# A change to a kernel

A Trainium2 kernel in raw Bass for eight cores. Each change is traced through the code before it is run; then its result is given, and at the end why.

## The inputs

From the reference program:

~~~python
D_MODEL = 1024
BATCH = 16
SEQ = 2048
DEPTH = 2
N_META = 16
HEAD_DIM = 64
N_Q_HEADS = D_MODEL // HEAD_DIM
N_KV_HEADS = N_Q_HEADS // 4
GQA_GROUP = N_Q_HEADS // N_KV_HEADS
WINDOW = 128
BLOCK = 128
POOL_WINDOWS = (2, 4, 8, 16)
N_POOL_GROUPS = len(POOL_WINDOWS)
POOL_GROUP_DIM = D_MODEL // N_POOL_GROUPS
D_FF = ((8 * D_MODEL // 3 + 255) // 256) * 256
N_MIXERS = 2
N_ATTN_LAYERS = (DEPTH + 1) // N_MIXERS
N_POOL_LAYERS = DEPTH // N_MIXERS
QKV_DIM = (N_Q_HEADS + 2 * N_KV_HEADS) * HEAD_DIM
RMS_EPS = 1e-6
NEG_INF = -1e30
kernel_name = 'hybrid_window_gqa_multiscale_pool_macaron'
def setup_inputs(seed: int = 0) -> dict:
    key = jax.random.key(seed)
    ks = jax.random.split(key, 16)
    nrm = jax.random.normal
    f32 = jnp.float32
    return {
        'x': nrm(ks[0], (BATCH, SEQ, D_MODEL), f32),
        'meta_tokens': nrm(ks[1], (N_META, D_MODEL), f32),
        'ffn_norm': 1.0 + 0.02 * nrm(ks[2], (DEPTH, 2, D_MODEL), f32),
        'w_gate_up': nrm(ks[3], (DEPTH, 2, D_MODEL, 2 * D_FF), f32) * D_MODEL ** -0.5,
        'w_down': nrm(ks[4], (DEPTH, 2, D_FF, D_MODEL), f32) * D_FF ** -0.5,
        'mixer_norm': 1.0 + 0.02 * nrm(ks[5], (DEPTH, D_MODEL), f32),
        'w_qkv': nrm(ks[6], (N_ATTN_LAYERS, D_MODEL, QKV_DIM), f32) * D_MODEL ** -0.5,
        'q_norm': 1.0 + 0.02 * nrm(ks[7], (N_ATTN_LAYERS, HEAD_DIM), f32),
        'k_norm': 1.0 + 0.02 * nrm(ks[8], (N_ATTN_LAYERS, HEAD_DIM), f32),
        'sink_logit': nrm(ks[9], (N_ATTN_LAYERS, N_Q_HEADS), f32),
        'w_o': nrm(ks[10], (N_ATTN_LAYERS, N_Q_HEADS * HEAD_DIM, D_MODEL), f32) * (N_Q_HEADS * HEAD_DIM) ** -0.5,
        'w_pool_in': nrm(ks[11], (N_POOL_LAYERS, D_MODEL, D_MODEL), f32) * D_MODEL ** -0.5,
        'w_pool_group': nrm(ks[12], (N_POOL_LAYERS, N_POOL_GROUPS, POOL_GROUP_DIM, POOL_GROUP_DIM), f32) * POOL_GROUP_DIM ** -0.5,
        'pool_scale': 1.0 + 0.02 * nrm(ks[13], (N_POOL_LAYERS, D_MODEL), f32),
        'w_pool_out': nrm(ks[14], (N_POOL_LAYERS, D_MODEL, D_MODEL), f32) * D_MODEL ** -0.5,
    }
~~~

## The kernel

This version passes the check below. Parts that the changes do not touch are left out, as marked.

~~~python
import numpy as np
from contextlib import ExitStack
import concourse.bass as bass
import concourse.mybir as mybir
from concourse.bass_utils import run_bass_kernel_spmd
F32 = mybir.dt.float32
BF16 = mybir.dt.bfloat16
AF = mybir.ActivationFunctionType
ALU = mybir.AluOpType
AX = mybir.AxisListType
D = 1024
SEQ = 2048
NM = 16
L = SEQ + NM
KC = 8
NJ = 22
EPS = 1e-6
MASKED = -1.0e7
SLOPES = [2.0 ** (-8.0 * (h + 1) / 16.0) for h in range(16)]
class Buf:
    __slots__ = ("name", "w", "prev", "r", "lo", "hi", "ov", "grp", "excl")
    def __init__(self, name, lo=None, hi=None, grp=None, excl=False):
        self.name = name
        self.excl = excl
        self.w = []
        self.prev = set()
        self.r = []
        self.grp = grp
        self.lo = lo
        self.hi = hi
        self.ov = []
class Op:
    __slots__ = ("idx", "eng", "thr", "fn", "dur", "deps", "sem", "inc", "nbytes", "val", "end", "done")
    def __init__(self, idx, eng, thr, fn, dur, deps, sem, inc, nbytes):
        self.idx = idx
        self.eng = eng
        self.thr = thr
        self.fn = fn
        self.dur = dur
# ... lines 40 to 46 left out
PRIO = {"C": 0, "MW": 1, "ML": 1, "MS": 2, "M": 3, "N": 4, "NL": 5, "R": 6, "S": 7, "W": 8, "F": 9}
SEMLAT = 0.15
class Rec:
    def __init__(self):
        self.ops = []
        self.bufs = []
        self.semkeys = []
    def buf(self, name, lo=None, size=None, grp=None, excl=False):
        b = Buf(name, lo, None if lo is None else lo + size, grp, excl)
        if lo is not None:
            for o in self.bufs:
                if o.lo < b.hi and b.lo < o.hi and (grp is None or o.grp != grp):
                    o.ov.append(b)
                    b.ov.append(o)
            self.bufs.append(b)
        return b
    def _add(self, eng, thr, fn, dur, reads, writes, sem, inc, nbytes, also):
        idx = len(self.ops)
        deps = set()
        for b in reads:
            deps.update(b.w)
            if b.excl:
                deps.update(r for r in b.r if self.ops[r].eng != eng)
        for b in writes:
            if also and b.w:
                deps.update(b.prev)
                deps.update(b.r)
                continue
            prev = set(b.w)
            prev.update(b.r)
            for o in b.ov:
                prev.update(o.w)
                prev.update(o.r)
            b.prev = prev
            deps.update(prev)
        op = Op(idx, eng, thr, fn, dur, deps, sem, inc, nbytes)
        self.ops.append(op)
        for b in reads:
            b.r.append(idx)
        for b in writes:
            if also and b.w:
                b.w.append(idx)
            else:
                b.w = [idx]
                b.r = []
        return op
    def op(self, eng, thr, fn, dur, reads=(), writes=(), also=False):
        return self._add(eng, thr, fn, dur, reads, writes, eng, 1, 0, also)
    def dma(self, eng, thr, semkey, items, nbytes, reads=(), writes=()):
        if semkey not in self.semkeys:
            self.semkeys.append(semkey)
        dur = (0.9 if eng == "pool" else 0.06) * len(items)
        return self._add(eng, thr, items, dur, reads, writes, semkey, 16 * len(items), nbytes, False)
    def place(self):
        ops = self.ops
        fifo = {}
        for o in ops:
            fifo.setdefault((o.eng, o.thr), []).append(o)
        pos = {k: 0 for k in fifo}
        free = {e: 0.0 for e in ("pe", "act", "dve", "pool", "sp")}
        dma_free = 0.0
        order = {e: [] for e in free}
        left = len(ops)
        cand = {}
        def start_of(k):
            i = pos[k]
            if i >= len(fifo[k]):
                return None
            o = fifo[k][i]
            t = 0.0
            for d in o.deps:
                p = ops[d]
                if not p.done:
                    return None
                e = p.end + (0.0 if p.eng == o.eng and p.eng == "pe" else SEMLAT)
                if e > t:
                    t = e
# ... lines 124 to 161 left out
    def emit(self, order, block, semobj, last):
# ... lines 163 to 183 left out
        def _(h):
            run("sp", h)
            for s, v in last.items():
                h.wait_ge(semobj[s], v)
        @block.tensor
        def _(h):
            run("pe", h)
        @block.scalar
        def _(h):
            run("act", h)
        @block.vector
        def _(h):
            run("dve", h)
        @block.gpsimd
        def _(h):
            run("pool", h)
def t_pe(*ns):
    return sum(n / 2400.0 + 0.003 for n in ns)
def t_dve(n):
    return 0.16 + n / 960.0
def t_act(n):
    return 0.2 + n / 1200.0
U0 = [(0, 400), (400, 384), (784, 256)]
U1 = [(1040, 512), (1552, 512)]
U0L = [(16, 512), (528, 512)]
def subtiles(tiles):
    t0 = tiles[0][0]
    n = sum(x for _, x in tiles)
    s = 208 if n == 1040 else 256
    return [(t0 + i, s) for i in range(0, n, s)]
def build_program(ffns=4):
    nc = bass.Bass("TRN2", target_bir_lowering=False)
    def din(name, shape):
        return nc.dram_tensor(name, list(shape), F32, kind="ExternalInput").ap()
# ... lines 218 to 233 left out
    outT = nc.dram_tensor("outT", [2, 128, KC, SEQ], F32, kind="ExternalOutput").ap()
    hd = [[nc.dram_tensor("h%d_%d" % (k, s), [128, KC, L], F32, kind="Internal").ap() for s in range(2)] for k in range(5)]
    qd = [nc.dram_tensor("q_%d" % s, [17, 128, D], BF16, kind="Internal").ap() for s in range(2)]
    R = Rec()
    with ExitStack() as st:
        ent = st.enter_context
        TOT = 212736
        sb = ent(nc.sbuf_tensor("sb", [128, TOT // 4], F32))
        ps = ent(nc.psum_tensor("ps", [128, 8, 512], F32))
        def carve(off, nbytes, dt=F32):
            a = sb[:, off // 4:(off + nbytes) // 4]
            return a.bitcast(BF16) if dt == BF16 else a
        class Area:
            def __init__(self, base):
                self.at = base
            def take(self, nbytes, dt=F32):
                off = self.at
                self.at += (nbytes + 31) // 32 * 32
                assert self.at <= TOT, (self.at, TOT)
                return off, carve(off, nbytes, dt)
        ar = Area(0)
        _, CST = ar.take(832)
        _, IDF = ar.take(512)
        _, IDB = ar.take(256, BF16)
        _, ONE = ar.take(256, BF16)
        gains = CST[:, 0:48].rearrange("p (g k) -> p g k", k=KC)
        slopeP = CST[:, 48:52]
        cbP = CST[:, 52:116].rearrange("p (g q) -> p g q", g=4)
        cvec = CST[:, 116:136]
        gq = CST[:, 136:137]
        gk = CST[:, 137:138]
        epsc = CST[:, 138:139]
        nhalf = CST[:, 139:140]
        invc = CST[:, 140:204].rearrange("p (g e) -> p g e", e=16)
        Bc = R.buf("cst")
        BPS = [R.buf("ps%d" % i, excl=True) for i in range(8)]
        XNo, XN = ar.take(KC * 1040 * 2, BF16)
        ACo, AC = ar.take(NJ * 1040 * 2, BF16)
        NW = 5
        Wt = [ar.take(5632, BF16) for _ in range(NW)]
        NR = 3
        Rt = [ar.take(4160) for _ in range(NR)]
        HNo, HN = ar.take(8192)
        NT = 3
        Tt = [ar.take(2048) for _ in range(NT)]
        SQo, SQ = ar.take(4096, BF16)
        _, RX = ar.take(1024)
        _, RY = ar.take(1024)
        BW = [R.buf("w%d" % i) for i in range(NW)]
        BR = [R.buf("r%d" % i) for i in range(NR)]
        BT = [R.buf("t%d" % i) for i in range(NT)]
        BHN, BSQ, BRX, BRY = R.buf("hn"), R.buf("sq"), R.buf("rx"), R.buf("ry")
        XNB = {}
        ACB = {}
        MIX = ar.at
        rot = {}
        def nxt(key, n):
            v = rot.get(key, 0)
            rot[key] = (v + 1) % n
            return v
        HB = {}
        def h_new(stage, s, t0, t1):
            e = (t0, t1, [R.buf("h") for _ in range(KC)])
            HB.setdefault((stage, s), []).append(e)
            return e[2]
        def h_bufs(stage, s, t0, t1, m=None):
            if stage < 0:
                return []
            out = []
            got = 0
            for a, b, bufs in HB[(stage, s)]:
                if a < t1 and t0 < b:
                    got += min(b, t1) - max(a, t0)
                    out += bufs if m is None else [bufs[m]]
            assert got == t1 - t0, (stage, s, t0, t1, got)
            return out
        def h_ap(stage, s, t0, t1):
            return xT[s, :, :, t0:t1] if stage < 0 else hd[stage][s][:, :, t0:t1]
        R.dma("sp", "C", "cst", [(CST, cst_d), (IDF, idn_d)], 150000, writes=[Bc])
        R.op("dve", "C", lambda h: h.memset(ONE, 1.0), 0.2, writes=[Bc])
        R.op("dve", "C", lambda h: h.tensor_copy(out=IDB, in_=IDF), 0.2, reads=[Bc], writes=[Bc])
        def ffn_unit(s, f, tiles, src, dst):
            t0 = tiles[0][0]
            nt = sum(n for _, n in tiles)
            subs = subtiles(tiles)
            XV = XN[:, 0:KC * nt].rearrange("p (k t) -> p k t", k=KC)
            AV = AC[:, 0:NJ * nt].rearrange("p (j t) -> p j t", j=NJ)
            kx = ("x", nt)
            if kx not in XNB:
                XNB[kx] = [R.buf("xn", XNo, KC * 1040 * 2, "xn%d" % nt) for _ in subs]
                ACB[kx] = [[R.buf("ac", ACo + 2 * (j * nt + a - t0), 2 * n, "ac%d" % nt) for a, n in tiles] for j in range(NJ)]
            bx = XNB[kx]
            for i, (a, n) in enumerate(subs):
                Hv = HN[:, 0:KC * n].rearrange("p (k t) -> p k t", k=KC)
                Sv = SQ[:, 0:KC * n].rearrange("p (k t) -> p k t", k=KC)
                R.dma("sp", "NL", "hn", [(Hv, h_ap(src, s, a, a + n))], 128 * KC * n * 4, reads=h_bufs(src, s, a, a + n), writes=[BHN])
                for q in range(2):
                    R.op("act", "N", lambda h, Hv=Hv, Sv=Sv, q=q: h.activation(out=Sv[:, 4 * q:4 * q + 4, :], in_=Hv[:, 4 * q:4 * q + 4, :], func=AF.Square),
                         t_act(4 * n), reads=[BHN], writes=[BSQ], also=q > 0)
                def mm(h, Sv=Sv, n=n):
                    for k in range(KC):
                        ins = h.matmul(ps[:, 3, :n], lhsT=ONE, rhs=Sv[:, k, :], start=(k == 0), stop=(k == KC - 1))
                    return ins
                R.op("pe", "N", mm, t_pe(*[n] * KC), reads=[BSQ, Bc], writes=[BPS[3]])
                R.op("act", "N", lambda h, n=n: h.activation(out=RX[:, :n], in_=ps[:, 3, :n], func=AF.Identity, scale=1.0 / D, bias=epsc),
                     t_act(n) + 0.1, reads=[BPS[3], Bc], writes=[BRX])
                R.op("pool", "N", lambda h, n=n: h.tensor_tensor(out=RY[:, :n], in0=RX[:, :n], in1=nhalf.to_broadcast([128, n]), op=ALU.pow),
                     0.5 + n * 0.01, reads=[BRX, Bc], writes=[BRY])
                for k in range(KC):
                    R.op("dve", "N", lambda h, k=k, a=a, n=n, Hv=Hv: h.scalar_tensor_tensor(
                        out=XV[:, k, a - t0:a - t0 + n], in0=Hv[:, k, :], scalar=gains[:, f, k:k + 1], in1=RY[:, :n], op0=ALU.mult, op1=ALU.mult),
                        t_dve(n), reads=[BHN, BRY, Bc], writes=[bx[i]], also=k > 0)
            def xbufs(a, n):
                return [bx[i] for i, (c, m) in enumerate(subs) if c < a + n and a < c + m]
            for j in range(NJ):
                w = nxt("w", NW)
                Wv = Wt[w][1][:, 0:2048].rearrange("p (g k c) -> p g k c", g=2, k=KC)
                R.dma("pool", "W", "w%d" % w, [(Wt[w][1][:, 0:2048], wgu[f, :, j, :])], 128 * 2048 * 4, writes=[BW[w]])
                for ti, (a, n) in enumerate(tiles):
                    pg = nxt("gu", 2)
                    for g in range(2):
                        def mm(h, g=g, pg=pg, a=a, n=n, Wv=Wv):
                            for k in range(KC):
                                ins = h.matmul(ps[:, 2 * pg + g, :n], lhsT=Wv[:, g, k, :], rhs=XV[:, k, a - t0:a - t0 + n], start=(k == 0), stop=(k == KC - 1))
                            return ins
                        R.op("pe", "F", mm, t_pe(*[n] * KC), reads=[BW[w]] + xbufs(a, n), writes=[BPS[2 * pg + g]])
                    t = nxt("t", NT)
                    T = Tt[t][1]
                    R.op("act", "F", lambda h, pg=pg, n=n, T=T: h.activation(out=T[:, :n], in_=ps[:, 2 * pg, :n], func=AF.Tanh, scale=0.5),
                         t_act(n), reads=[BPS[2 * pg]], writes=[BT[t]])
                    R.op("dve", "F", lambda h, pg=pg, n=n, T=T: h.scalar_tensor_tensor(out=T[:, :n], in0=T[:, :n], scalar=1.0, in1=ps[:, 2 * pg, :n], op0=ALU.add, op1=ALU.mult),
                         t_dve(n), reads=[BT[t], BPS[2 * pg]], writes=[BT[t]])
                    R.op("dve", "F", lambda h, pg=pg, n=n, T=T, j=j, a=a: h.tensor_tensor(out=AV[:, j, a - t0:a - t0 + n], in0=T[:, :n], in1=ps[:, 2 * pg + 1, :n], op=ALU.mult),
                         t_dve(n), reads=[BT[t], BPS[2 * pg + 1]], writes=[ACB[kx][j][ti]])
            hb = h_new(dst, s, t0, t0 + nt)
            for m in range(KC):
                w = nxt("w", NW)
                Wv = Wt[w][1][:, 0:2816].rearrange("p (j c) -> p j c", j=NJ)
                R.dma("pool", "W", "w%d" % w, [(Wt[w][1][:, 0:2816], wd[f, :, m, :])], 128 * 2816 * 4, writes=[BW[w]])
                r = nxt("r", NR)
                Rv = Rt[r][1][:, 0:nt]
                R.dma("sp", "R", "rl%d" % r, [(Rv, h_ap(src, s, t0, t0 + nt)[:, m, :])], 128 * nt * 4, reads=h_bufs(src, s, t0, t0 + nt, m), writes=[BR[r]])
                for ti, (a, n) in enumerate(tiles):
                    bk = nxt("dn", 3)
                    for half in range(2):
                        def mm(h, half=half, bk=bk, a=a, n=n, Wv=Wv):
                            for j in range(11 * half, 11 * half + 11):
                                ins = h.matmul(ps[:, bk, :n], lhsT=Wv[:, j, :], rhs=AV[:, j, a - t0:a - t0 + n], start=(j == 0), stop=(j == NJ - 1))
                            return ins
# ... lines 383 to 391 left out
        def mtake(area, name, nbytes, dt=F32):
            off, a = area.take(nbytes, dt)
            return a, R.buf(name, off, nbytes)
# ... lines 395 to 402 left out
        BK = [R.buf("K%d" % b, Ko, 4 * L, "K") for b in range(17)]
        BV = [R.buf("V%d" % b, Vo, 17 * 768, "V") for b in range(17)]
        aq = Area(QKV0)
        WQ, BWQ = mtake(aq, "wq", 16384, BF16)
        WQ = WQ.rearrange("p (k c) -> p k c", k=KC)
        WKV, BWKV = mtake(aq, "wkv", 8192, BF16)
        WKV = WKV.rearrange("p (k c) -> p k c", k=KC)
        HQ, BHQ = mtake(aq, "hq", KC * 272 * 4)
        SB = [mtake(aq, "sb%d" % i, 2048, BF16) for i in range(2)]
        XQ = [mtake(aq, "xq%d" % i, 2048, BF16) for i in range(2)]
        SF, BSF = mtake(aq, "sf", 2560, BF16)
        QN = [mtake(aq, "qn%d" % i, 2048, BF16) for i in range(2)]
        KN = [mtake(aq, "kn%d" % i, 1024) for i in range(2)]
        QS = [mtake(aq, "qs%d" % i, 2048, BF16) for i in range(2)]
        CX = [mtake(aq, "cx%d" % i, 128) for i in range(2)]
        CY = [mtake(aq, "cy%d" % i, 128) for i in range(2)]
        at = Area(QKV0)
        WO, BWO = mtake(at, "wo", 16384, BF16)
        WO = WO.rearrange("p (k c) -> p k c", k=KC)
        NABS, Btab = mtake(at, "nabs", 1536)
        NABS = NABS.rearrange("p (r a) -> p r a", r=3)
# ... lines 424 to 426 left out
        QT = [mtake(at, "qt%d" % i, 2048, BF16) for i in range(2)]
        TM = [mtake(at, "tm%d" % i, 6144) for i in range(2)]
        TMM, BTMM = mtake(at, "tmm", 2048)
        PT = [mtake(at, "pt%d" % i, 3072, BF16) for i in range(4)]
        PM = [mtake(at, "pm%d" % i, 1024, BF16) for i in range(2)]
        RD = [mtake(at, "rd%d" % i, 2048) for i in range(2)]
        OT, BOT = mtake(at, "ot", 8 * 272 * 2, BF16)
        RS = [mtake(at, "res%d" % i, 1088) for i in range(3)]
        BQD = [[R.buf("qd") for _ in range(17)] for _ in range(2)]
        def attention(s, first):
# ... lines 437 to 448 left out
            def load_h(a, n):
                Hv = HQ[:, 0:KC * n].rearrange("p (k t) -> p k t", k=KC)
                R.dma("sp", "ML", "hq", [(Hv, h_ap(src, s, a, a + n))], 128 * KC * n * 4, reads=h_bufs(src, s, a, a + n), writes=[BHQ])
                return Hv
            def part1(b):
# ... lines 454 to 463 left out
                xv = xq_[:, 0:KC * nk].rearrange("p (k t) -> p k t", k=KC)
                R.op("act", "M", lambda h: h.activation(out=sv, in_=Hb, func=AF.Square), t_act(8 * nk), reads=[BHQ], writes=[bsb])
                R.op("dve", "M", lambda h: h.tensor_tensor(out=xv, in0=Hb, in1=gains[:, 4, :].rearrange("p (k o) -> p k o", o=1).to_broadcast([128, KC, nk]), op=ALU.mult),
                     t_dve(8 * nk), reads=[BHQ, Bc], writes=[bxq])
                def mms(h):
                    for k in range(KC):
                        ins = h.matmul(ps[:nk, 7, 0:1], lhsT=sv[:, k, :], rhs=ONE[:, 0:1], start=(k == 0), stop=(k == KC - 1))
                    return ins
                R.op("pe", "M", mms, 0.5, reads=[bsb, Bc], writes=[BPS[7]])
                for bk, W_, bw, c0 in ((6, WKV, BWKV, 0), (4, WQ, BWQ, 0), (5, WQ, BWQ, 512)):
                    def mm(h, bk=bk, W_=W_, c0=c0):
                        for k in range(KC):
                            ins = h.matmul(ps[:nk, bk, :], lhsT=xv[:, k, :], rhs=W_[:, k, c0:c0 + 512], start=(k == 0), stop=(k == KC - 1))
                        return ins
                    R.op("pe", "M", mm, t_pe(*[512] * 8), reads=[bxq, bw], writes=[BPS[bk]])
                cx, bcx = CX[i]
                cy, bcy = CY[i]
                R.op("dve", "M", lambda h: h.tensor_scalar(out=cx[:nk, 20:21], in0=ps[:nk, 7, 0:1], scalar1=1.0 / D, scalar2=EPS, op0=ALU.mult, op1=ALU.add),
                     0.2, reads=[BPS[7]], writes=[bcx])
                R.op("dve", "M", lambda h: h.tensor_scalar(out=cx[:nk, 21:22], in0=cx[:nk, 20:21], scalar1=64.0 * EPS, scalar2=None, op0=ALU.mult),
                     0.2, reads=[bcx], writes=[bcx])
                R.op("act", "M", lambda h: h.activation(out=SF[:nk, 1024:1280], in_=ps[:nk, 6, 0:256], func=AF.Square), t_act(256), reads=[BPS[6]], writes=[BSF])
                for g in range(2):
                    R.op("act", "M", lambda h, g=g: h.activation(out=SF[:nk, 512 * g:512 * g + 512], in_=ps[:nk, 4 + g, :], func=AF.Square),
                         t_act(512), reads=[BPS[4 + g]], writes=[BSF], also=True)
                R.op("dve", "M", lambda h: h.tensor_reduce(out=cx[:nk, 0:20], in_=SF[:nk, :].rearrange("p (h d) -> p h d", d=64), axis=AX.X, op=ALU.add),
                     t_dve(1280), reads=[BSF, bcx], writes=[bcx])
                R.op("dve", "M", lambda h: h.tensor_scalar(out=cx[:nk, 0:20], in0=cx[:nk, 0:20], scalar1=cx[:nk, 21:22], scalar2=None, op0=ALU.add),
                     0.2, reads=[bcx], writes=[bcx])
                R.op("pool", "M", lambda h: h.tensor_tensor(out=cy[:nk, 0:21], in0=cx[:nk, 0:21], in1=nhalf[:nk, :].to_broadcast([nk, 21]), op=ALU.pow),
                     1.0, reads=[bcx, Bc], writes=[bcy])
                R.op("dve", "M", lambda h: h.tensor_tensor(out=cy[:nk, 0:20], in0=cy[:nk, 0:20], in1=cvec[:nk, :], op=ALU.mult),
                     0.2, reads=[bcy, Bc], writes=[bcy])
                kn, bkn = KN[i]
                qn, bqn = QN[i]
                R.op("dve", "M", lambda h: h.tensor_tensor(out=kn[:nk, :].rearrange("p (h d) -> p h d", d=64), in0=ps[:nk, 6, 0:256].rearrange("p (h d) -> p h d", d=64),
                                                           in1=cy[:nk, 16:20].rearrange("p (h o) -> p h o", o=1).to_broadcast([nk, 4, 64]), op=ALU.mult),
                     t_dve(256), reads=[BPS[6], bcy], writes=[bkn])
                R.op("act", "M", lambda h: h.activation(out=Vt[:nk, b, :, 0:3:2, :], in_=ps[:nk, 6, 256:512].rearrange("p (r x d) -> p r x d", r=2, x=2),
                                                        func=AF.Identity, scale=cy[:nk, 20:21]),
                     t_act(256) + 0.1, reads=[BPS[6], bcy], writes=[BV[b]])
                for g in range(2):
                    R.op("dve", "M", lambda h, g=g: h.tensor_tensor(
                        out=qn[:nk, 512 * g:512 * g + 512].rearrange("p (h d) -> p h d", d=64), in0=ps[:nk, 4 + g, :].rearrange("p (h d) -> p h d", d=64),
                        in1=cy[:nk, 8 * g:8 * g + 8].rearrange("p (h o) -> p h o", o=1).to_broadcast([nk, 8, 64]), op=ALU.mult),
                        t_dve(512), reads=[BPS[4 + g], bcy], writes=[bqn], also=g > 0)
            def part2(b):
                ks, nk = blocks[b]
# ... lines 512 to 516 left out
                def mk(h):
                    for r in range(2):
                        ins = h.transpose(ps[:, 6, 128 * r:128 * r + nk], kn[:nk, 128 * r:128 * r + 128], IDF[:nk, :nk])
                    return ins
                R.op("pe", "M", mk, 0.6, reads=[bkn, Bc], writes=[BPS[6]])
                tb = ps[:, 7, :].bitcast(BF16)
                def mq(h):
                    for c in range(8):
                        ins = h.transpose(tb[:, 128 * c:128 * c + nk], qn[:nk, 128 * c:128 * c + 128], IDB[:nk, :nk])
                    return ins
                R.op("pe", "M", mq, 0.7, reads=[bqn, Bc], writes=[BPS[7]])
                R.op("dve", "M", lambda h: h.tensor_scalar(out=Kt[:, :, ks:ks + nk], in0=ps[:, 6, 0:256].rearrange("p (r t) -> p r t", r=2)[:, :, 0:nk],
# ... lines 529 to 551 left out
            def scores(qb, p):
                b = qb + 1
                ks, nq = blocks[b]
                W = 4 * nq
# ... lines 556 to 567 left out
                    def mmm(h):
                        for kv in range(4):
                            ins = h.matmul(ps[32 * kv:32 * kv + 32, bk, :W], lhsT=Km[:, kv, :], rhs=qv[:, (kv // 2) * W:(kv // 2) * W + W],
                                           start=True, stop=True, tile_position=(0, 32 * kv))
                        return ins
# ... lines 573 to 586 left out
                for r, (kb, tab, btab) in enumerate(kbs):
                    kks, nk = blocks[kb]
                    bks = [4 + nxt("s", 2) for _ in range(2)]
                    def mm(h, bks=bks, kks=kks, nk=nk):
                        for x in range(2):
                            ins = h.matmul(ps[:nk, bks[x], :W], lhsT=Kt[64 * x:64 * x + 64, p, kks:kks + nk], rhs=qv[64 * x:64 * x + 64, p * W:p * W + W], start=True, stop=True)
                        return ins
# ... lines 594 to 601 left out
                for x in range(2):
                    tm, btm = TM[tms[x]]
                    pi = nxt("pt", 4)
                    pt, bpt = PT[pi]
                    out["pt"].append(pi)
                    kv = 2 * p + x
                    for g in range(4):
                        R.op("act", "M", lambda h, g=g, kv=kv, tm=tm, pt=pt: h.activation(
                            out=pt.rearrange("p (r w) -> p r w", r=3)[:, 0:nr, g * nq:(g + 1) * nq], in_=tm.rearrange("p (r w) -> p r w", r=3)[:, 0:nr, g * nq:(g + 1) * nq],
                            func=AF.Exp, scale=SLOPES[4 * kv + g]),
                            t_act(nr * nq), reads=[btm], writes=[bpt], also=g > 0)
                return out
            def pv(o):
                b, nq, p = o["b"], o["nq"], o["p"]
                W = 4 * nq
                pm, bpm = PM[o["pm"]]
                ri = nxt("rd", 2)
                rd, brd = RD[ri]
                for x in range(2):
                    kv = 2 * p + x
                    pt, bpt = PT[o["pt"][x]]
                    def mm(h, x=x, kv=kv, pt=pt):
                        h.matmul(ps[:, 6 + x, :W], lhsT=Vm[32 * kv:32 * kv + 32, :], rhs=pm[32 * kv:32 * kv + 32, :W], start=True, stop=False, tile_position=(32 * kv, 0))
                        for r, kb in enumerate(o["kbs"]):
                            nk = blocks[kb][1]
                            ins = h.matmul(ps[:, 6 + x, :W], lhsT=Vt[:nk, kb, p, x:x + 2, :].rearrange("p x d -> p (x d)"), rhs=pt[:nk, r * 512:r * 512 + W],
                                           start=False, stop=(r == len(o["kbs"]) - 1))
                        return ins
                    R.op("pe", "M", mm, t_pe(*[W] * (1 + len(o["kbs"]))), reads=[BVm, bpm, bpt] + [BV[kb] for kb in o["kbs"]], writes=[BPS[6 + x]])
                    lo = 64 * (1 - x)
                    R.op("act", "M", lambda h, x=x, lo=lo: h.activation(out=rd[lo:lo + 64, :W], in_=ps[lo:lo + 64, 6 + x, :W], func=AF.Copy),
                         t_act(W), reads=[BPS[6 + x]], writes=[brd], also=x > 0)
                R.op("dve", "M", lambda h: h.reciprocal(out=rd[:, :W], in_=rd[:, :W]), 0.16 + 8 * W / 960.0, reads=[brd], writes=[brd])
                return ri
            def fin(o, ri):
                b, nq, p = o["b"], o["nq"], o["p"]
                W = 4 * nq
                rd, brd = RD[ri]
                g0 = 0 if b < 3 else (b - 1) // 2 * 256 + 16
                ng = 272 if b < 3 else 256
                ov = OT[:, 0:8 * ng].rearrange("p (c t) -> p c t", c=8)
                a0 = blocks[b][0] - g0
                for x in range(2):
                    lo, lr = 64 * x, 64 * (1 - x)
                    first_o = x == 0 and p == 0 and (b == 0 or (b > 2 and b % 2 == 1))
                    R.op("dve", "M", lambda h, x=x, lo=lo, lr=lr: h.tensor_tensor(
                        out=ov[lo:lo + 64, 4 * p:4 * p + 4, a0:a0 + nq], in0=ps[lo:lo + 64, 6 + x, :W].rearrange("p (g a) -> p g a", g=4),
                        in1=rd[lr:lr + 64, :W].rearrange("p (g a) -> p g a", g=4), op=ALU.mult),
                        t_dve(W), reads=[BPS[6 + x], brd], writes=[BOT], also=not first_o)
                if p == 1 and b in (2, 4, 6, 8, 10, 12, 14, 16):
                    oproj(g0, ng, ov)
            def oproj(g0, ng, ov):
                hb = h_new(dst, s, g0, g0 + ng)
                for m in range(KC):
                    ri = nxt("res", 3)
                    rv, brv = RS[ri]
                    R.dma("sp", "ML", "res%d" % ri, [(rv[:, 0:ng], h_ap(src, s, g0, g0 + ng)[:, m, :])], 128 * ng * 4, reads=h_bufs(src, s, g0, g0 + ng, m), writes=[brv])
                    bk = 4 + nxt("s", 2)
                    def mm(h, m=m, bk=bk):
                        for c in range(8):
                            ins = h.matmul(ps[:, bk, :ng], lhsT=WO[:, c, 128 * m:128 * m + 128], rhs=ov[:, c, :], start=(c == 0), stop=(c == 7))
                        return ins
                    R.op("pe", "M", mm, t_pe(*[ng] * 8), reads=[BWO, BOT], writes=[BPS[bk]])
                    R.op("dve", "M", lambda h, bk=bk, rv=rv: h.tensor_tensor(out=rv[:, 0:ng], in0=ps[:, bk, :ng], in1=rv[:, 0:ng], op=ALU.add),
                         t_dve(ng), reads=[BPS[bk], brv], writes=[brv])
                    R.dma("sp", "MS", "ress%d" % ri, [(hd[dst][s][:, m, g0:g0 + ng], rv[:, 0:ng])], 128 * ng * 4, reads=[brv], writes=[hb[m]])
            work = [(qb, p) for qb in range(-1, 16) for p in range(2)]
# ... lines 669 to 682 left out
        print(MIX, aq.at, at.at, TOT)
        ap_ = Area(MIX)
        WI, BWI = mtake(ap_, "wi", 16384, BF16)
        WI = WI.rearrange("p (k c) -> p k c", k=KC)
        WP, BWP = mtake(ap_, "wp", 16384, BF16)
        WP = WP.rearrange("p (k c) -> p k c", k=KC)
        tmpo = ap_.at
        HP, BHP = mtake(ap_, "hp", KC * 430 * 4)
        XP, BXP = mtake(ap_, "xp", KC * 430 * 2, BF16)
        SP_, BSP = mtake(ap_, "sp", KC * 430 * 2, BF16)
        PLo, PL = ap_.take(KC * 414 * 2, BF16)
        BPL = [R.buf("pl%d" % i, PLo, KC * 414 * 2, "PL") for i in range(KC)]
        PX, BPX = mtake(ap_, "px", 1728)
        PY, BPY = mtake(ap_, "py", 1728)
        UU = [mtake(ap_, "u%d" % i, 1792) for i in range(2)]
        TT = [mtake(ap_, "tt%d" % i, 1792) for i in range(2)]
        PR = [mtake(ap_, "pr%d" % i, 1664) for i in range(3)]
        PS_, BPSM = mtake(ap_, "psm", 128)
        aw = Area(tmpo)
        WT, BWT = mtake(aw, "wt", 16384, BF16)
        WT = WT.rearrange("p (k c) -> p k c", k=KC)
        WG, BWG = mtake(aw, "wg", 4096, BF16)
        WG = WG.rearrange("p (k c) -> p k c", k=KC)
        SC, BSC = mtake(aw, "sc", 4096)
        def poolmix(s):
            src, dst = 3, 4
            R.dma("pool", "MW", "pwt", [(WT, wpiT_d)], 128 * 8192 * 4, writes=[BWT])
            R.dma("pool", "MW", "pwg", [(WG, wpg_d)], 128 * 2048 * 4, writes=[BWG])
            R.dma("sp", "ML", "psc", [(SC, scb_d)], 128 * 4096, writes=[BSC])
            R.dma("pool", "MW", "pwp", [(WP, wpo_d)], 128 * 8192 * 4, writes=[BWP])
            for m in range(KC):
                for gg in range(2):
                    bk = 4 + nxt("p", 4)
                    def mm(h, m=m, gg=gg, bk=bk):
                        for g2 in range(2):
                            g = 2 * gg + g2
                            for kk in range(2):
                                ins = h.matmul(ps[:, bk, 256 * g2:256 * g2 + 256], lhsT=WT[:, 2 * g + kk, 128 * m:128 * m + 128], rhs=WG[:, 2 * g + kk, :],
                                               start=(kk == 0), stop=(kk == 1))
                        return ins
                    R.op("pe", "M", mm, t_pe(*[256] * 4), reads=[BWT, BWG], writes=[BPS[bk]])
                    R.op("dve", "M", lambda h, m=m, gg=gg, bk=bk: h.tensor_tensor(out=WI[:, m, 512 * gg:512 * gg + 512], in0=ps[:, bk, :], in1=SC[:, 512 * gg:512 * gg + 512], op=ALU.mult),
                         t_dve(512), reads=[BPS[bk], BSC], writes=[BWI], also=m + gg > 0)
            outs = [(0, 413), (413, 826), (826, 1239), (1239, 1652), (1652, 2064)]
            for o0, o1 in outs:
                no = o1 - o0
                i0, i1 = max(0, o0 - 8), min(L, o1 + 8)
                n = i1 - i0
                Hv = HP[:, 0:KC * n].rearrange("p (k t) -> p k t", k=KC)
                Sv = SP_[:, 0:KC * n].rearrange("p (k t) -> p k t", k=KC)
                Xv = XP[:, 0:KC * n].rearrange("p (k t) -> p k t", k=KC)
                Pv = PL[:, 0:KC * no].rearrange("p (k t) -> p k t", k=KC)
                R.dma("sp", "ML", "hp", [(Hv, h_ap(src, s, i0, i1))], 128 * KC * n * 4, reads=h_bufs(src, s, i0, i1), writes=[BHP])
                for q in range(4):
                    R.op("act", "M", lambda h, q=q, Hv=Hv, Sv=Sv: h.activation(out=Sv[:, 2 * q:2 * q + 2, :], in_=Hv[:, 2 * q:2 * q + 2, :], func=AF.Square),
                         t_act(2 * n), reads=[BHP], writes=[BSP], also=q > 0)
                bk = 4 + nxt("p", 4)
                def mms(h, bk=bk, n=n, Sv=Sv):
                    for k in range(KC):
                        ins = h.matmul(ps[:, bk, :n], lhsT=ONE, rhs=Sv[:, k, :], start=(k == 0), stop=(k == KC - 1))
                    return ins
                R.op("pe", "M", mms, t_pe(*[n] * 8), reads=[BSP, Bc], writes=[BPS[bk]])
                R.op("act", "M", lambda h, bk=bk, n=n: h.activation(out=PX[:, :n], in_=ps[:, bk, :n], func=AF.Identity, scale=1.0 / D, bias=epsc),
                     t_act(n) + 0.1, reads=[BPS[bk], Bc], writes=[BPX])
                R.op("pool", "M", lambda h, n=n: h.tensor_tensor(out=PY[:, :n], in0=PX[:, :n], in1=nhalf.to_broadcast([128, n]), op=ALU.pow),
                     0.5 + n * 0.01, reads=[BPX, Bc], writes=[BPY])
                for k in range(KC):
                    R.op("dve", "M", lambda h, k=k, n=n, Hv=Hv, Xv=Xv: h.scalar_tensor_tensor(
                        out=Xv[:, k, :], in0=Hv[:, k, :], scalar=gains[:, 5, k:k + 1], in1=PY[:, :n], op0=ALU.mult, op1=ALU.mult),
                        t_dve(n), reads=[BHP, BPY, Bc], writes=[BXP], also=k > 0)
                for ch in range(KC):
                    g = ch // 2
                    hw = 1 << g
                    ui = ch % 2
                    U, bu = UU[ui]
                    bk = 4 + nxt("p", 4)
                    def mm(h, ch=ch, bk=bk, n=n, Xv=Xv):
                        for k in range(KC):
                            ins = h.matmul(ps[:, bk, :n], lhsT=WI[:, k, 128 * ch:128 * ch + 128], rhs=Xv[:, k, :], start=(k == 0), stop=(k == KC - 1))
                        return ins
                    R.op("pe", "M", mm, t_pe(*[n] * 8), reads=[BWI, BXP], writes=[BPS[bk]])
                    x0 = 8 + i0 - o0
                    if x0 > 0:
                        R.op("dve", "M", lambda h, U=U: h.memset(U[:, 0:8], 0.0), 0.1, writes=[bu])
                    if o1 == L:
                        R.op("dve", "M", lambda h, U=U, no=no: h.memset(U[:, 8 + no:16 + no], 0.0), 0.1, writes=[bu])
                    R.op("act", "M", lambda h, U=U, x0=x0, n=n, bk=bk: h.activation(out=U[:, x0:x0 + n], in_=ps[:, bk, :n], func=AF.Copy),
                         t_act(n), reads=[BPS[bk]], writes=[bu])
                    cur, bcur = U, bu
                    w_ = 1
                    lv = 0
                    ln = no + 16
                    while w_ <= hw:
                        T, bt = TT[lv % 2]
                        ln -= w_
                        R.op("dve", "M", lambda h, cur=cur, T=T, w_=w_, ln=ln: h.tensor_tensor(out=T[:, 0:ln], in0=cur[:, 0:ln], in1=cur[:, w_:w_ + ln], op=ALU.add),
                             t_dve(ln), reads=[bcur], writes=[bt])
                        cur, bcur = T, bt
                        w_ *= 2
# ... lines 782 to 798 left out
                for m in range(KC):
# ... lines 800 to 802 left out
                    bk = 4 + nxt("p", 4)
                    def mm(h, m=m, bk=bk, no=no, Pv=Pv):
                        for c in range(8):
                            ins = h.matmul(ps[:, bk, :no], lhsT=WP[:, c, 128 * m:128 * m + 128], rhs=Pv[:, c, :], start=(c == 0), stop=(c == 7))
                        return ins
# ... lines 808 to 811 left out
        def ffn(s, f):
            src = (-1, 1, 2, 4)[f]
            dst = (0, 2, 3, 5)[f]
            for tiles in ((U0L if f == 3 else U0), U1):
                ffn_unit(s, f, tiles, src, dst)
# ... lines 817 to 832 left out
        sems = {k: ent(nc.semaphore("s_" + k)) for k in ["pe", "act", "dve", "pool", "sp"]}
        for k in R.semkeys:
            sems[k] = ent(nc.semaphore("d_" + k))
# ... lines 836 to 845 left out
_CACHE = {}
def _fm(v):
    return np.ascontiguousarray(v.reshape(KC, 128).T)
def _wfm(w):
    return np.ascontiguousarray(w.reshape(KC, 128, -1).transpose(1, 0, 2))
# ... lines 851 to 873 left out
def kernel(x, meta_tokens, ffn_norm, w_gate_up, w_down, mixer_norm, w_qkv, q_norm, k_norm,
# ... lines 875 to 903 left out
    cst[:, 136] = np.tile(np.asarray(q_norm[0], f), 2)
    cst[:, 137] = np.tile(np.asarray(k_norm[0], f), 2)
# ... lines 906 to 936 left out
~~~

## The check

Each version is built for the chip and then run in the instruction-level simulator with its race detector on. The run must end, and the outputs must be finite and agree with the reference within bounds. A version can fail by a data race, a semaphore race, a deadlock, NaN or inf, wrong values, a read of memory that it has not written, or a refusal by the build. The simulator fills memory that was never written with NaN and refuses most reads of bytes that still belong to an earlier tile.

## Change 1, to the kernel above

~~~diff
--- before.py
+++ after.py
@@ -95,7 +95,7 @@
     def dma(self, eng, thr, semkey, items, nbytes, reads=(), writes=()):
         if semkey not in self.semkeys:
             self.semkeys.append(semkey)
-        dur = (0.9 if eng == "pool" else 0.06) * len(items)
+        dur = (0.6 if eng == "pool" else 0.06) * len(items)
         return self._add(eng, thr, items, dur, reads, writes, semkey, 16 * len(items), nbytes, False)
     def place(self):
         ops = self.ops
@@ -277,12 +277,12 @@
         NT = 3
         Tt = [ar.take(2048) for _ in range(NT)]
         SQo, SQ = ar.take(4096, BF16)
-        _, RX = ar.take(1024)
-        _, RY = ar.take(1024)
+        RA = [(ar.take(32)[1], R.buf("ra")) for _ in range(2)]
+        RB = [(ar.take(32)[1], R.buf("rb")) for _ in range(2)]
         BW = [R.buf("w%d" % i) for i in range(NW)]
         BR = [R.buf("r%d" % i) for i in range(NR)]
         BT = [R.buf("t%d" % i) for i in range(NT)]
-        BHN, BSQ, BRX, BRY = R.buf("hn"), R.buf("sq"), R.buf("rx"), R.buf("ry")
+        BHN, BSQ = R.buf("hn"), R.buf("sq")
         XNB = {}
         ACB = {}
         MIX = ar.at
@@ -312,6 +312,28 @@
         R.dma("sp", "C", "cst", [(CST, cst_d), (IDF, idn_d)], 150000, writes=[Bc])
         R.op("dve", "C", lambda h: h.memset(ONE, 1.0), 0.2, writes=[Bc])
         R.op("dve", "C", lambda h: h.tensor_copy(out=IDB, in_=IDF), 0.2, reads=[Bc], writes=[Bc])
+        def rms_rows(Sv, n, bk, thr, bsq, bh):
+            nb = -(-n // 128)
+            m = -(-n // nb)
+            blk = [(min(i * m, n - m), m) for i in range(nb)]
+            i = nxt("rr", 2)
+            ra, bra = RA[i]
+            rb, brb = RB[i]
+            def mm(h):
+                for j, (a, w) in enumerate(blk):
+                    for k in range(KC):
+                        ins = h.matmul(ps[:w, bk, 508 + j:509 + j], lhsT=Sv[:, k, a:a + w], rhs=ONE[:, 0:1], start=(k == 0), stop=(k == KC - 1))
+                return ins
+            R.op("pe", thr, mm, 0.5 * nb, reads=[bsq, Bc], writes=[BPS[bk]])
+            R.op("dve", thr, lambda h: h.tensor_scalar(out=ra[:m, 0:nb], in0=ps[:m, bk, 508:508 + nb], scalar1=1.0 / D, scalar2=EPS, op0=ALU.mult, op1=ALU.add),
+                 0.2, reads=[BPS[bk]], writes=[bra])
+            R.op("pool", thr, lambda h: h.tensor_tensor(out=rb[:m, 0:nb], in0=ra[:m, 0:nb], in1=nhalf[:m, :].to_broadcast([m, nb]), op=ALU.pow),
+                 0.6 + 0.15 * nb, reads=[bra, Bc], writes=[brb])
+            def mt(h):
+                for j, (a, w) in enumerate(blk):
+                    ins = h.transpose(ps[:, bk, a:a + w], rb[:w, j:j + 1].to_broadcast([w, 128]), IDF[:w, :w])
+                return ins
+            R.op("pe", thr, mt, 0.25 * nb, reads=[brb, Bc], writes=[BPS[bk]])
         def ffn_unit(s, f, tiles, src, dst):
             t0 = tiles[0][0]
             nt = sum(n for _, n in tiles)
@@ -330,19 +352,11 @@
                 for q in range(2):
                     R.op("act", "N", lambda h, Hv=Hv, Sv=Sv, q=q: h.activation(out=Sv[:, 4 * q:4 * q + 4, :], in_=Hv[:, 4 * q:4 * q + 4, :], func=AF.Square),
                          t_act(4 * n), reads=[BHN], writes=[BSQ], also=q > 0)
-                def mm(h, Sv=Sv, n=n):
-                    for k in range(KC):
-                        ins = h.matmul(ps[:, 3, :n], lhsT=ONE, rhs=Sv[:, k, :], start=(k == 0), stop=(k == KC - 1))
-                    return ins
-                R.op("pe", "N", mm, t_pe(*[n] * KC), reads=[BSQ, Bc], writes=[BPS[3]])
-                R.op("act", "N", lambda h, n=n: h.activation(out=RX[:, :n], in_=ps[:, 3, :n], func=AF.Identity, scale=1.0 / D, bias=epsc),
-                     t_act(n) + 0.1, reads=[BPS[3], Bc], writes=[BRX])
-                R.op("pool", "N", lambda h, n=n: h.tensor_tensor(out=RY[:, :n], in0=RX[:, :n], in1=nhalf.to_broadcast([128, n]), op=ALU.pow),
-                     0.5 + n * 0.01, reads=[BRX, Bc], writes=[BRY])
+                rms_rows(Sv, n, 3, "N", BSQ, BHN)
                 for k in range(KC):
                     R.op("dve", "N", lambda h, k=k, a=a, n=n, Hv=Hv: h.scalar_tensor_tensor(
-                        out=XV[:, k, a - t0:a - t0 + n], in0=Hv[:, k, :], scalar=gains[:, f, k:k + 1], in1=RY[:, :n], op0=ALU.mult, op1=ALU.mult),
-                        t_dve(n), reads=[BHN, BRY, Bc], writes=[bx[i]], also=k > 0)
+                        out=XV[:, k, a - t0:a - t0 + n], in0=Hv[:, k, :], scalar=gains[:, f, k:k + 1], in1=ps[:, 3, :n], op0=ALU.mult, op1=ALU.mult),
+                        t_dve(n), reads=[BHN, BPS[3], Bc], writes=[bx[i]], also=k > 0)
             def xbufs(a, n):
                 return [bx[i] for i, (c, m) in enumerate(subs) if c < a + n and a < c + m]
             for j in range(NJ):
@@ -491,7 +505,7 @@
                 R.op("dve", "M", lambda h: h.tensor_scalar(out=cx[:nk, 0:20], in0=cx[:nk, 0:20], scalar1=cx[:nk, 21:22], scalar2=None, op0=ALU.add),
                      0.2, reads=[bcx], writes=[bcx])
                 R.op("pool", "M", lambda h: h.tensor_tensor(out=cy[:nk, 0:21], in0=cx[:nk, 0:21], in1=nhalf[:nk, :].to_broadcast([nk, 21]), op=ALU.pow),
-                     1.0, reads=[bcx, Bc], writes=[bcy])
+                     3.7, reads=[bcx, Bc], writes=[bcy])
                 R.op("dve", "M", lambda h: h.tensor_tensor(out=cy[:nk, 0:20], in0=cy[:nk, 0:20], in1=cvec[:nk, :], op=ALU.mult),
                      0.2, reads=[bcy, Bc], writes=[bcy])
                 kn, bkn = KN[i]
@@ -631,7 +645,7 @@
                     lo = 64 * (1 - x)
                     R.op("act", "M", lambda h, x=x, lo=lo: h.activation(out=rd[lo:lo + 64, :W], in_=ps[lo:lo + 64, 6 + x, :W], func=AF.Copy),
                          t_act(W), reads=[BPS[6 + x]], writes=[brd], also=x > 0)
-                R.op("dve", "M", lambda h: h.reciprocal(out=rd[:, :W], in_=rd[:, :W]), 0.16 + 8 * W / 960.0, reads=[brd], writes=[brd])
+                R.op("dve", "M", lambda h: h.reciprocal(out=rd[:, :W], in_=rd[:, :W]), 0.16 + 0.006 * W, reads=[brd], writes=[brd])
                 return ri
             def fin(o, ri):
                 b, nq, p = o["b"], o["nq"], o["p"]
@@ -692,8 +706,6 @@
         SP_, BSP = mtake(ap_, "sp", KC * 430 * 2, BF16)
         PLo, PL = ap_.take(KC * 414 * 2, BF16)
         BPL = [R.buf("pl%d" % i, PLo, KC * 414 * 2, "PL") for i in range(KC)]
-        PX, BPX = mtake(ap_, "px", 1728)
-        PY, BPY = mtake(ap_, "py", 1728)
         UU = [mtake(ap_, "u%d" % i, 1792) for i in range(2)]
         TT = [mtake(ap_, "tt%d" % i, 1792) for i in range(2)]
         PR = [mtake(ap_, "pr%d" % i, 1664) for i in range(3)]
@@ -737,19 +749,11 @@
                     R.op("act", "M", lambda h, q=q, Hv=Hv, Sv=Sv: h.activation(out=Sv[:, 2 * q:2 * q + 2, :], in_=Hv[:, 2 * q:2 * q + 2, :], func=AF.Square),
                          t_act(2 * n), reads=[BHP], writes=[BSP], also=q > 0)
                 bk = 4 + nxt("p", 4)
-                def mms(h, bk=bk, n=n, Sv=Sv):
-                    for k in range(KC):
-                        ins = h.matmul(ps[:, bk, :n], lhsT=ONE, rhs=Sv[:, k, :], start=(k == 0), stop=(k == KC - 1))
-                    return ins
-                R.op("pe", "M", mms, t_pe(*[n] * 8), reads=[BSP, Bc], writes=[BPS[bk]])
-                R.op("act", "M", lambda h, bk=bk, n=n: h.activation(out=PX[:, :n], in_=ps[:, bk, :n], func=AF.Identity, scale=1.0 / D, bias=epsc),
-                     t_act(n) + 0.1, reads=[BPS[bk], Bc], writes=[BPX])
-                R.op("pool", "M", lambda h, n=n: h.tensor_tensor(out=PY[:, :n], in0=PX[:, :n], in1=nhalf.to_broadcast([128, n]), op=ALU.pow),
-                     0.5 + n * 0.01, reads=[BPX, Bc], writes=[BPY])
+                rms_rows(Sv, n, bk, "M", BSP, BHP)
                 for k in range(KC):
-                    R.op("dve", "M", lambda h, k=k, n=n, Hv=Hv, Xv=Xv: h.scalar_tensor_tensor(
-                        out=Xv[:, k, :], in0=Hv[:, k, :], scalar=gains[:, 5, k:k + 1], in1=PY[:, :n], op0=ALU.mult, op1=ALU.mult),
-                        t_dve(n), reads=[BHP, BPY, Bc], writes=[BXP], also=k > 0)
+                    R.op("dve", "M", lambda h, k=k, n=n, Hv=Hv, Xv=Xv, bk=bk: h.scalar_tensor_tensor(
+                        out=Xv[:, k, :], in0=Hv[:, k, :], scalar=gains[:, 5, k:k + 1], in1=ps[:, bk, :n], op0=ALU.mult, op1=ALU.mult),
+                        t_dve(n), reads=[BHP, BPS[bk], Bc], writes=[BXP], also=k > 0)
                 for ch in range(KC):
                     g = ch // 2
                     hw = 1 << g
~~~

### Trace

1. Hunks in order.
- `dma`: the pool cost estimate goes from 0.9 to 0.6.
- `RX`, `RY` (1024 bytes each) become `RA`, `RB`, two slots of 32 bytes each. `BRX`, `BRY` go, and `MIX` moves down.
- New `rms_rows`: PE sums into columns 508.. of bank `bk`, DVE writes `ra`, Pool pow writes `rb`, PE transposes write columns 0..n-1 of the same bank.
- `ffn_unit`: the norm block becomes `rms_rows(Sv, n, 3, "N", BSQ, BHN)`, and the DVE multiply takes `ps[:, 3, :n]` as `in1`.
- `part1` pow and `pv` reciprocal: cost numbers only.
- `poolmix`: `PX`, `PY` and their blocks go; `rms_rows` runs on the rotating bank `bk`, and the DVE multiply reads `ps[:, bk, :n]`.

2. Cost numbers. Could a new duration reorder instructions into a deadlock or a race? Durations feed `place`, which is partly left out. The dependencies come from `_add`, in recording order, and always point to a smaller `idx`. Each `fifo[(eng, thr)]` is filled in `idx` order, so the smallest unplaced op is always at the head of its list with all its dependencies placed. A new order therefore still respects every edge, and no cycle can form.

3. Space. 2048 bytes become 4 x 32 = 128, so `MIX` falls by 1920 bytes, a multiple of 32. Every area above starts lower, and the assert in `take` is easier to meet. Removing `px` and `py` shrinks the pool area as well. `RA` and `RB` buffers have no `lo`, but their bytes lie below `MIX` and belong to no other area, so no overlap edge is missing.

4. Block arithmetic in `rms_rows`.
- n=208: nb=2, m=104, blocks (0,104),(104,104).
- n=256: nb=2, m=128, blocks (0,128),(128,128).
- Pool tile 0: inputs 0..421, n=421, nb=4, m=106, blocks at 0, 106, 212, 315; the last overlaps columns 315..317.
- Middle pool tile: 818..1247, n=429, m=108, starts 0, 108, 216, 321; overlap 321..323.
- Last: 1644..2064, n=420, m=105, starts 0, 105, 210, 315, with no overlap.

All columns 0..n-1 are covered. nb is at most 4, so the sums use 508..511, inside the 512-column bank, and n ≤ 429 stays below 508. A 32-byte slot holds 8 floats for nb ≤ 4.

5. First PE op. `ps[:w, bk, 508 + j:509 + j]` has `lhsT=Sv[:, k, a:a + w]` (128 x w, bf16) and `rhs=ONE[:, 0:1]`, giving w x 1, the same form as `mms` in `part1`. Does group j=1's `start` destroy group j=0? The Trainium skill, on PSUM, says a first matmul clears bits over the bank and its quadrants but not data, and harm arises only when an open group continues. Here the j loop is outside and k inside, so group 0 is finished before group 1 starts. Its value stands.

6. DVE reads `ps[:m, bk, 508:508 + nb]`. Every block has w == m, so rows 0..m-1 of each column are written. It writes `ra[:m, 0:nb]`; Pool reads exactly that range and writes `rb[:m, 0:nb]`. Pool touches SBUF only: `ra`, `nhalf` and `rb`. The broadcast of `nhalf[:m, :]` to [m, nb] is well formed. No unwritten byte is read.

7. Transposes. `in_` is `rb[:w, j:j + 1].to_broadcast([w, 128])`, w x 128 fp32 with step 0 along the free dimension; identity `IDF[:w, :w]` fp32; output `ps[:, bk, a:a + w]`, 128 x w fp32. Shapes agree: out[p, t] = rb[t, j] on all 128 partitions, which is the row of reciprocal roots broadcast over partitions. Is a step of 0 on a PE operand acceptable? The partition dimension still steps one row, and a later dim is an element step copied as written, so step 0 can be encoded. The column-step range in the TensorE page concerns fast weight load, and fp32 is outside that. What the builder itself checks on this operand is not printed, which leaves some risk.

8. Do overlapping columns accumulate? At n=421, columns 315..317 are written by block 2 and again by block 3. If the transpose added, the result would double. `mk` in `part2` transposes fp32 into bank 6 columns 0..255 directly over columns the WKV matmuls have written with bits set, and the K result depends on it overwriting. The same instruction overwrites here too, and both writes carry the same token's value: block 2 row 103 and block 3 row 0 are both token 315. Both are PE writes, which the skill says land in issue order.

9. Bank ordering within a call. The sums set `BPS[bk].w=[mm]`; the DVE read goes into `r`. The transposes write `BPS[bk]` without `also`, so they depend on both the sum and the DVE read, and on Pool through `brb`. The transposes then reset `w` and `r`. The eight multiplies read `BPS[bk]` and depend on the transposes. The next writer of the bank depends on all eight reads. No PE write meets a DVE read in one bank.

10. Is bank 3, now held much longer, written by gate/up while the norm still needs it? Gate/up with pg=1, g=1 writes bank 3. Those ops are recorded after all subtiles of the unit, so they carry the eight last reads as dependencies. The next unit's sums depend on the DVE read of the previous "up" result. Down uses `nxt("dn", 3)`, banks 0..2. The longer hold costs time but loses no edge.

11. In `poolmix`, `bk` rotates over banks 4..7. The channel loop takes bk+1, bk+2, bk+3, then bk again at the fourth channel, whose matmul also reads `BXP` and so waits for all eight multiplies, besides the bank edge. The multiply lambda binds `bk=bk`; without that, the later reassignments of `bk` would have made it read another bank in some tiles. The closures in `rms_rows` use its own locals, fresh per call, and `Sv` is a parameter.

12. Slot reuse. `nxt("rr", 2)` alternates slots; call i+2 rewriting `ra` depends on the Pool reader, and `rb` on the PE reader. Interleaved "N" and "M" threads share the rotation, and the recorded edges cover both.

13. The new multiply operand: `in0=Hv` SBUF, `scalar=gains` SBUF pointer, `in1=ps` PSUM. The skill allows at most one tensor input from PSUM on VectorE, and there is one. The output is bf16 in SBUF, so no narrow PSUM write arises. `BHN`/`BHP` readers remain the squares and the multiplies, so the "hn" and "hp" loads wait as before. `bh` is unused.

14. Values: (sum/D + EPS)^-0.5 in fp32 as before, copied by transpose. `ACT` `Identity` becomes DVE multiply-add with the same constants. Removed names `RX`, `RY`, `PX`, `PY` appear in no other printed line; the omitted lines cannot be checked.

15. Weighing. No fault was found. The riskiest new access is the broadcast transpose into the bank that still holds the sums; `R.op("pe", thr, mt, ..., reads=[brb, Bc], writes=[BPS[bk]])` orders it after the DVE read, and the columns are disjoint. The forecast is a pass, with a builder refusal of the step-0 PE operand as the leftover risk.

Verdict before the run: it passes the check (chance of passing: 88 in 100).

### Result

The version passed the check. It also gave the right result on a Trainium2 chip.

## Why change 1 passed

A near version read memory that it had not written, or went out of bounds:

~~~text
RuntimeError: Attempt to read data for psum tensor ps (id: 1) accessed memory that's partially uninitialized
~~~

From that version to this one:

~~~diff
--- before.py
+++ after.py
@@ -315,6 +315,6 @@
         def rms_rows(Sv, n, bk, thr, bsq, bh):
             nb = -(-n // 128)
-            m = n // nb if n % nb == 0 else 128
-            blk = [(i * m, min(m, n - i * m)) for i in range(nb)]
+            m = -(-n // nb)
+            blk = [(min(i * m, n - m), m) for i in range(nb)]
             i = nxt("rr", 2)
             ra, bra = RA[i]
@@ -326,7 +326,7 @@
                 return ins
             R.op("pe", thr, mm, 0.5 * nb, reads=[bsq, Bc], writes=[BPS[bk]])
-            R.op("dve", thr, lambda h: h.tensor_scalar(out=ra[:, 0:nb], in0=ps[:, bk, 508:508 + nb], scalar1=1.0 / D, scalar2=EPS, op0=ALU.mult, op1=ALU.add),
+            R.op("dve", thr, lambda h: h.tensor_scalar(out=ra[:m, 0:nb], in0=ps[:m, bk, 508:508 + nb], scalar1=1.0 / D, scalar2=EPS, op0=ALU.mult, op1=ALU.add),
                  0.2, reads=[BPS[bk]], writes=[bra])
-            R.op("pool", thr, lambda h: h.tensor_tensor(out=rb[:, 0:nb], in0=ra[:, 0:nb], in1=nhalf.to_broadcast([128, nb]), op=ALU.pow),
+            R.op("pool", thr, lambda h: h.tensor_tensor(out=rb[:m, 0:nb], in0=ra[:m, 0:nb], in1=nhalf[:m, :].to_broadcast([m, nb]), op=ALU.pow),
                  0.6 + 0.15 * nb, reads=[bra, Bc], writes=[brb])
             def mt(h):
~~~

The easiest place to break is the small DVE read of the sums in `rms_rows`. The matmuls write `ps[:w, bk, 508 + j:509 + j]`, so column 508+j holds sums only on partitions 0..w-1 of its block. The line `blk = [(min(i * m, n - m), m) for i in range(nb)]` makes every `w` equal to `m`, and the read `ps[:m, bk, 508:508 + nb]` takes exactly those rows.

The near version kept a short last block and read `ps[:, bk, 508:508 + nb]` on all 128 partitions. For n=208 it had m=104, so rows 104..127 of columns 508 and 509 were not written by these matmuls. For n=421 it had m=128 and a last block of 37, leaving rows 37..127 of column 511. That fits the message "partially uninitialized" for `ps`; which call was met first is not named, and n=208 in bank 3 is likely.

The price of equal blocks is overlap: at n=421 the last block starts at 315 while the third covers 212..317. The transposes then write columns 315..317 twice with the same tokens' values. The passing run agrees with the reference, so the second write did not add. The rule, that a read may cover only written PSUM, comes from the message and the check.

The trace in hindsight. The forecast was right. Step 6 decided it ("every block has w == m, so rows 0..m-1 of each column are written"), with step 4's recounted blocks (104, 128, 106, 108, 105) behind it.

Step 11 counts the banks of the channel loop: "bk+1, bk+2, bk+3, then bk again at the fourth channel". `mm` takes `bk` afresh per channel, so the fourth channel does return to the first bank; that count holds. 

Step 8 argued overwriting from `mk`, whose columns had been written by matmuls; the passing run and the chip's right result bear it out. The result also settles step 7's doubt about the step-0 operand `rb[:w, j:j + 1].to_broadcast([w, 128])`. Steps 2 and 14 rested partly on left-out lines.

To carry over. When a reduction is split into blocks whose results land on PSUM partitions, compare the partitions each block writes, for every length including the uneven ones, with the partitions the next instruction reads.
